# Deferred evacuation of the merge-gate units: the closure that finishes a gate tile and stores it to the `g_d` scratch

A Trainium2 kernel in Tile, reviewed for correctness before it was run.

## The reference

~~~python
import math
import jax, jax.numpy as jnp
from jax import lax
import numpy as np
D_MODEL = 1024
BATCH = 1
SEQ = 1024
DEPTH = 1
SSM_D_INNER = D_MODEL
SSM_HEAD_DIM = 64
SSM_HEADS = SSM_D_INNER // SSM_HEAD_DIM
SSM_GROUPS = 4
SSM_D_STATE = 128
SSM_CONV = 4
SSM_CHUNK = 128
SSM_CONV_DIM = SSM_D_INNER + 2 * SSM_GROUPS * SSM_D_STATE
SB_HEAD_DIM = 128
SB_HEADS = 4
SB_QBLK = 128
NSA_HEAD_DIM = 64
NSA_Q_HEADS = 8
NSA_KV_HEADS = 2
CMP_STRIDE = 16
CMP_LEN = 2 * CMP_STRIDE
SEL_BLOCK = 64
N_SEL = 8
WINDOW = 512
NSA_QBLK = 32
D_FF = 11 * D_MODEL // 4
FFN_CONV = 3
NORM_EPS = 1e-6
NEG = -1e30
BIG = 1e30
IN_SPLIT_SIZES = (SSM_D_INNER, SSM_CONV_DIM, SSM_HEADS, 3 * SB_HEADS * SB_HEAD_DIM,
                  NSA_Q_HEADS * NSA_HEAD_DIM, 6 * NSA_KV_HEADS * NSA_HEAD_DIM, 3 * NSA_Q_HEADS, 3 * D_MODEL)
D_IN = sum(IN_SPLIT_SIZES)
kernel_name = "hybrid_ssd_stickbreak_nsa_block"
def rms_norm(x, w):
    xf = x.astype(jnp.float32)
    y = xf * lax.rsqrt(jnp.mean(xf * xf, axis=-1, keepdims=True) + NORM_EPS)
    return (y * w.astype(jnp.float32)).astype(x.dtype)
def causal_dwconv(x, w, b):
    k, c = w.shape
    out = lax.conv_general_dilated(x, w[:, None, :].astype(x.dtype), window_strides=(1,),
                                   padding=[(k - 1, 0)], dimension_numbers=('NWC', 'WIO', 'NWC'),
                                   feature_group_count=c)
    return out + b.astype(x.dtype)
def masked_softmax(s, mask):
    p = jax.nn.softmax(jnp.where(mask, s, NEG), axis=-1)
    return jnp.where(mask, p, 0.0)
def alibi_slopes(n):
    return jnp.asarray(2.0 ** (-8.0 * np.arange(1, n + 1) / n), dtype=jnp.float32)
def split_points():
    return np.cumsum(np.array(IN_SPLIT_SIZES))[:-1].tolist()
def ssd_chunked(x, dt, a, bmat, cmat):
    bsz, s, h, p = x.shape
    g, n = bmat.shape[2], bmat.shape[3]
    hg = h // g
    nc = s // SSM_CHUNK
    def chunks(t, tail):
        return jnp.moveaxis(t.reshape((bsz, nc, SSM_CHUNK) + tail), 1, 0)
    xc = chunks(x, (g, hg, p))
    dtc = chunks(dt, (g, hg))
    bc = chunks(bmat, (g, n))
    cc = chunks(cmat, (g, n))
    a = a.reshape(g, hg)
    tri = jnp.tril(jnp.ones((SSM_CHUNK, SSM_CHUNK), dtype=bool))[None, :, :, None, None]
    def step(state, inp):
        x_c, dt_c, b_c, c_c = inp
        acum = jnp.cumsum(dt_c * a, axis=1)
        seg = acum[:, :, None] - acum[:, None, :]
        decay = jnp.exp(jnp.where(tri, seg, -jnp.inf))
        cb = jnp.einsum('btgn,bsgn->btsg', c_c, b_c)
        w = cb[..., None] * decay * dt_c[:, None]
        y = jnp.einsum('btsgh,bsghp->btghp', w, x_c)
        y = y + jnp.einsum('btgn,bghpn->btghp', c_c, state) * jnp.exp(acum)[..., None]
        to_end = jnp.exp(acum[:, -1:] - acum) * dt_c
        state = (state * jnp.exp(acum[:, -1])[..., None, None]
                 + jnp.einsum('bsgh,bsghp,bsgn->bghpn', to_end, x_c, b_c))
        return state, y
    state0 = jnp.zeros((bsz, g, hg, p, n), jnp.float32)
    _, ys = lax.scan(step, state0, (xc, dtc, bc, cc))
    return jnp.moveaxis(ys, 0, 1).reshape(bsz, s, h, p)
def ssm_mixer(z, xbc, dt_raw, conv_w, conv_b, dt_bias, a_log, d_skip, norm_w):
    bsz, s, _ = z.shape
    xbc = jax.nn.silu(causal_dwconv(xbc, conv_w, conv_b))
    xs, bm, cm = jnp.split(xbc, [SSM_D_INNER, SSM_D_INNER + SSM_GROUPS * SSM_D_STATE], axis=-1)
    xs = xs.reshape(bsz, s, SSM_HEADS, SSM_HEAD_DIM).astype(jnp.float32)
    bm = bm.reshape(bsz, s, SSM_GROUPS, SSM_D_STATE).astype(jnp.float32)
    cm = cm.reshape(bsz, s, SSM_GROUPS, SSM_D_STATE).astype(jnp.float32)
    dt = jax.nn.softplus(dt_raw.astype(jnp.float32) + dt_bias.astype(jnp.float32))
    a = -jnp.exp(a_log.astype(jnp.float32))
    y = ssd_chunked(xs, dt, a, bm, cm) + d_skip.astype(jnp.float32)[:, None] * xs
    y = y.reshape(bsz, s, SSM_D_INNER) * jax.nn.silu(z.astype(jnp.float32))
    yg = y.reshape(bsz, s, SSM_GROUPS, SSM_D_INNER // SSM_GROUPS)
    yg = yg * lax.rsqrt(jnp.mean(yg * yg, axis=-1, keepdims=True) + NORM_EPS)
    return (yg.reshape(bsz, s, SSM_D_INNER) * norm_w.astype(jnp.float32)).astype(z.dtype)
def stick_breaking_attention(qkv):
    bsz, s, _ = qkv.shape
    q, k, v = [jnp.moveaxis(t.reshape(bsz, s, SB_HEADS, SB_HEAD_DIM), 2, 1)
               for t in jnp.split(qkv, 3, axis=-1)]
    scale = SB_HEAD_DIM ** -0.5
    outs = []
    for i in range(s // SB_QBLK):
        q0 = i * SB_QBLK
        kl = q0 + SB_QBLK
        qb = q[:, :, q0:kl]
        zl = jnp.einsum('bhqd,bhkd->bhqk', qb, k[:, :, :kl]).astype(jnp.float32) * scale
        mask = jnp.arange(kl)[None, :] < (q0 + jnp.arange(SB_QBLK))[:, None]
        ls = jax.nn.log_sigmoid(zl)
        lk = jnp.where(mask, ls - zl, 0.0)
        later = lax.cumsum(lk, axis=3, reverse=True) - lk
        w = jnp.where(mask, jnp.exp(ls + later), 0.0)
        outs.append(jnp.einsum('bhqk,bhkd->bhqd', w.astype(v.dtype), v[:, :, :kl]))
    out = jnp.concatenate(outs, axis=2)
    return out.transpose(0, 2, 1, 3).reshape(bsz, s, SB_HEADS * SB_HEAD_DIM)
def compress_blocks(kraw, pos_emb, w1, w2):
    bsz, s, g, dh = kraw.shape
    chunks = kraw.reshape(bsz, s // CMP_STRIDE, CMP_STRIDE, g, dh)
    blocks = jnp.concatenate([chunks[:, :-1], chunks[:, 1:]], axis=2) + pos_emb[None, None, :, None, :].astype(kraw.dtype)
    blocks = blocks.transpose(0, 1, 3, 2, 4).reshape(bsz, s // CMP_STRIDE - 1, g, CMP_LEN * dh)
    return jax.nn.silu(blocks @ w1) @ w2
def nsa_attention(q, kv, gate, cmp_pos_k, cmp_w1_k, cmp_w2_k, cmp_pos_v, cmp_w1_v, cmp_w2_v):
    bsz, s, _ = q.shape
    g, hg, dh = NSA_KV_HEADS, NSA_Q_HEADS // NSA_KV_HEADS, NSA_HEAD_DIM
    q = q.reshape(bsz, s, g, hg, dh)
    k_cmp, v_cmp, k_sel, v_sel, k_win, v_win = [t.reshape(bsz, s, g, dh) for t in jnp.split(kv, 6, axis=-1)]
    gate = jax.nn.sigmoid(gate.astype(jnp.float32)).reshape(bsz, s, 3, g, hg)
    kc = compress_blocks(k_cmp, cmp_pos_k, cmp_w1_k, cmp_w2_k)
    vc = compress_blocks(v_cmp, cmp_pos_v, cmp_w1_v, cmp_w2_v)
    nc = kc.shape[1]
    cmp_end = jnp.arange(nc) * CMP_STRIDE + CMP_LEN - 1
    nb = s // SEL_BLOCK
    n_sel = min(N_SEL, nb)
    ratio = SEL_BLOCK // CMP_STRIDE
    ks_blk = k_sel.reshape(bsz, nb, SEL_BLOCK, g, dh).transpose(0, 3, 1, 2, 4)
    vs_blk = v_sel.reshape(bsz, nb, SEL_BLOCK, g, dh).transpose(0, 3, 1, 2, 4)
    kw = jnp.pad(k_win, ((0, 0), (WINDOW, 0), (0, 0), (0, 0)))
    vw = jnp.pad(v_win, ((0, 0), (WINDOW, 0), (0, 0), (0, 0)))
    slopes = alibi_slopes(NSA_Q_HEADS).reshape(g, hg)
    scale = dh ** -0.5
    bi = jnp.arange(bsz)[:, None, None, None]
    gi = jnp.arange(g)[None, :, None, None]
    blk_ids = jnp.arange(nb)
    def block(q0):
        qb = lax.dynamic_slice_in_dim(q, q0, NSA_QBLK, axis=1)
        gb = lax.dynamic_slice_in_dim(gate, q0, NSA_QBLK, axis=1)
        tpos = q0 + jnp.arange(NSA_QBLK)
        dist_c = tpos[:, None] - cmp_end[None, :]
        sc = (jnp.einsum('bqghd,bngd->bghqn', qb, kc).astype(jnp.float32) * scale
              - slopes[:, :, None, None] * dist_c.astype(jnp.float32))
        p_cmp = masked_softmax(sc, dist_c >= 0)
        o_cmp = jnp.einsum('bghqn,bngd->bqghd', p_cmp.astype(vc.dtype), vc)
        imp_pad = jnp.pad(p_cmp.sum(axis=2), ((0, 0), (0, 0), (0, 0), (1, 0)))
        imp = (imp_pad.reshape(bsz, g, NSA_QBLK, nb, ratio).sum(axis=-1)
               + jnp.pad(imp_pad[..., ratio::ratio], ((0, 0), (0, 0), (0, 0), (0, 1))))
        cur = tpos // SEL_BLOCK
        forced = ((blk_ids[None, :] == 0) | (blk_ids[None, :] == cur[:, None])
                  | (blk_ids[None, :] == cur[:, None] - 1))
        valid = blk_ids[None, :] * SEL_BLOCK <= tpos[:, None]
        imp = jnp.where(valid, jnp.where(forced, BIG, imp), NEG)
        _, idx = lax.top_k(imp, n_sel)
        ks = ks_blk[bi, gi, idx]
        vs = vs_blk[bi, gi, idx]
        pos = idx[..., None] * SEL_BLOCK + jnp.arange(SEL_BLOCK)
        dist_s = tpos[None, None, :, None, None] - pos
        ss = (jnp.einsum('bqghd,bgqnkd->bghqnk', qb, ks).astype(jnp.float32) * scale
              - slopes[None, :, :, None, None, None] * dist_s[:, :, None].astype(jnp.float32))
        ss = ss.reshape(bsz, g, hg, NSA_QBLK, n_sel * SEL_BLOCK)
        p_sel = masked_softmax(ss, (dist_s >= 0).reshape(bsz, g, 1, NSA_QBLK, n_sel * SEL_BLOCK))
        o_sel = jnp.einsum('bghqm,bgqmd->bqghd', p_sel.astype(vs.dtype),
                           vs.reshape(bsz, g, NSA_QBLK, n_sel * SEL_BLOCK, dh))
        kwb = lax.dynamic_slice_in_dim(kw, q0, WINDOW + NSA_QBLK, axis=1)
        vwb = lax.dynamic_slice_in_dim(vw, q0, WINDOW + NSA_QBLK, axis=1)
        wpos = q0 - WINDOW + jnp.arange(WINDOW + NSA_QBLK)
        dist_w = tpos[:, None] - wpos[None, :]
        wmask = (dist_w >= 0) & (dist_w < WINDOW) & (wpos[None, :] >= 0)
        sw = (jnp.einsum('bqghd,bkgd->bghqk', qb, kwb).astype(jnp.float32) * scale
              - slopes[:, :, None, None] * dist_w.astype(jnp.float32))
        o_win = jnp.einsum('bghqk,bkgd->bqghd', masked_softmax(sw, wmask).astype(vwb.dtype), vwb)
        out = (gb[:, :, 0, :, :, None] * o_cmp + gb[:, :, 1, :, :, None] * o_sel
               + gb[:, :, 2, :, :, None] * o_win)
        return out.astype(q.dtype)
    out = lax.map(block, jnp.arange(0, s, NSA_QBLK))
    return jnp.moveaxis(out, 0, 1).reshape(bsz, s, NSA_Q_HEADS * NSA_HEAD_DIM)
def setup_inputs(seed: int = 0) -> dict:
    key = jax.random.key(seed)
    ks = iter(jax.random.split(key, 40))
    L = DEPTH
    f32 = jnp.float32
    def nrm(shape, scale):
        return jax.random.normal(next(ks), shape, f32) * scale
    def gain(shape):
        return 1.0 + nrm(shape, 0.02)
    dt0 = jnp.exp(jax.random.uniform(next(ks), (L, SSM_HEADS), f32)
                  * (math.log(0.1) - math.log(1e-3)) + math.log(1e-3))
    dt_bias = dt0 + jnp.log(-jnp.expm1(-dt0))
    a_log = jnp.log(jax.random.uniform(next(ks), (L, SSM_HEADS), f32, minval=1.0, maxval=16.0))
    return {
        "x": nrm((BATCH, SEQ, D_MODEL), 1.0),
        "pre_mix_norm": gain((L, D_MODEL)),
        "w_in": nrm((L, D_MODEL, D_IN), D_MODEL ** -0.5),
        "ssm_conv_w": nrm((L, SSM_CONV, SSM_CONV_DIM), SSM_CONV ** -0.5),
        "ssm_conv_b": nrm((L, SSM_CONV_DIM), 0.01),
        "ssm_dt_bias": dt_bias,
        "ssm_a_log": a_log,
        "ssm_d": 1.0 + nrm((L, SSM_HEADS), 0.1),
        "ssm_norm": gain((L, SSM_D_INNER)),
        "cmp_pos_k": nrm((L, CMP_LEN, NSA_HEAD_DIM), 0.02),
        "cmp_w1_k": nrm((L, CMP_LEN * NSA_HEAD_DIM, NSA_HEAD_DIM), (CMP_LEN * NSA_HEAD_DIM) ** -0.5),
        "cmp_w2_k": nrm((L, NSA_HEAD_DIM, NSA_HEAD_DIM), NSA_HEAD_DIM ** -0.5),
        "cmp_pos_v": nrm((L, CMP_LEN, NSA_HEAD_DIM), 0.02),
        "cmp_w1_v": nrm((L, CMP_LEN * NSA_HEAD_DIM, NSA_HEAD_DIM), (CMP_LEN * NSA_HEAD_DIM) ** -0.5),
        "cmp_w2_v": nrm((L, NSA_HEAD_DIM, NSA_HEAD_DIM), NSA_HEAD_DIM ** -0.5),
        "w_br_ssm": nrm((L, SSM_D_INNER, D_MODEL), SSM_D_INNER ** -0.5),
        "w_br_sb": nrm((L, SB_HEADS * SB_HEAD_DIM, D_MODEL), (SB_HEADS * SB_HEAD_DIM) ** -0.5),
        "w_br_nsa": nrm((L, NSA_Q_HEADS * NSA_HEAD_DIM, D_MODEL), (NSA_Q_HEADS * NSA_HEAD_DIM) ** -0.5),
        "w_out": nrm((L, D_MODEL, D_MODEL), D_MODEL ** -0.5),
        "post_mix_norm": gain((L, D_MODEL)),
        "pre_ffn_norm": gain((L, D_MODEL)),
        "ffn_w_up": nrm((L, D_MODEL, 2 * D_FF), D_MODEL ** -0.5),
        "ffn_conv_w": nrm((L, FFN_CONV, 2 * D_FF), FFN_CONV ** -0.5),
        "ffn_conv_b": nrm((L, 2 * D_FF), 0.01),
        "ffn_w_down": nrm((L, D_FF, D_MODEL), D_FF ** -0.5),
        "post_ffn_norm": gain((L, D_MODEL)),
    }
def reference(x, pre_mix_norm, w_in, ssm_conv_w, ssm_conv_b, ssm_dt_bias, ssm_a_log, ssm_d, ssm_norm,
              cmp_pos_k, cmp_w1_k, cmp_w2_k, cmp_pos_v, cmp_w1_v, cmp_w2_v,
              w_br_ssm, w_br_sb, w_br_nsa, w_out, post_mix_norm, pre_ffn_norm,
              ffn_w_up, ffn_conv_w, ffn_conv_b, ffn_w_down, post_ffn_norm):
    bsz, s, _ = x.shape
    for l in range(DEPTH):
        h = rms_norm(x, pre_mix_norm[l])
        proj = h @ w_in[l]
        z, xbc, dt_raw, sb_qkv, nsa_q, nsa_kv, nsa_gate, merge_gate = jnp.split(proj, split_points(), axis=-1)
        y_ssm = ssm_mixer(z, xbc, dt_raw, ssm_conv_w[l], ssm_conv_b[l], ssm_dt_bias[l],
                          ssm_a_log[l], ssm_d[l], ssm_norm[l])
        y_sb = stick_breaking_attention(sb_qkv)
        y_nsa = nsa_attention(nsa_q, nsa_kv, nsa_gate, cmp_pos_k[l], cmp_w1_k[l], cmp_w2_k[l],
                              cmp_pos_v[l], cmp_w1_v[l], cmp_w2_v[l])
        gm = jax.nn.sigmoid(merge_gate.astype(jnp.float32)).reshape(bsz, s, 3, D_MODEL)
        mixed = (gm[:, :, 0] * (y_ssm @ w_br_ssm[l]) + gm[:, :, 1] * (y_sb @ w_br_sb[l])
                 + gm[:, :, 2] * (y_nsa @ w_br_nsa[l])).astype(x.dtype)
        x = x + rms_norm(mixed @ w_out[l], post_mix_norm[l])
        h = rms_norm(x, pre_ffn_norm[l])
        u = causal_dwconv(h @ ffn_w_up[l], ffn_conv_w[l], ffn_conv_b[l])
        gate, val = jnp.split(u, 2, axis=-1)
        f = (jax.nn.gelu(gate, approximate=True) * val) @ ffn_w_down[l]
        x = x + rms_norm(f, post_ffn_norm[l])
    return x
_drawn_inputs = setup_inputs
def setup_inputs(seed=0):
    import zlib
    import numpy as np
    out = dict(_drawn_inputs(seed))
    spreads = {}
    factors = {'ssm_conv_b': 5.428,
     'ssm_norm': 4.659,
     'cmp_pos_k': 64.0,
     'cmp_pos_v': 37.131,
     'post_mix_norm': 3.445,
     'pre_ffn_norm': 3.557,
     'ffn_conv_b': 7.039,
     'post_ffn_norm': 16.854,
     'cmp_w1_k': 4.773,
     'cmp_w2_k': 4.913}
    for name, (base, spread) in spreads.items():
        noise = np.random.default_rng([zlib.crc32(name.encode()), seed]).standard_normal(out[name].shape)
        drawn = base * np.exp(spread * noise) if base else spread * noise
        out[name] = __import__('jax').numpy.asarray(drawn.astype(out[name].dtype))
    for name, factor in factors.items():
        out[name] = (out[name] * factor).astype(out[name].dtype)
    return out
~~~

## The kernel before

This version produced NaN or inf:

~~~text
NonfiniteError: g_d_77 has 65536 nan elements, 100%
~~~

Parts that the change does not touch are left out, as marked.

~~~python
import itertools
from contextlib import ExitStack, nullcontext
from functools import partial
import numpy as np
import concourse.bass as bass
import concourse.tile as tile
from concourse import mybir
from concourse._compat import with_exitstack
F32 = mybir.dt.float32
R32 = mybir.dt.float32r
BF = mybir.dt.bfloat16
AF = mybir.ActivationFunctionType
OP = mybir.AluOpType
AX = mybir.AxisListType.X
PSUM = bass.MemoryType.PSUM
DRAM = bass.MemoryType.DRAM
T = 1024
DM = 1024
EPS = 1e-6
NEG = -1e30
NFF = 22
HEADS_G = 4
SB_SCALE = 128.0 ** -0.5
PV_PRE, PV_FFN, PV_SSM, PV_D, PV_CW, PV_CB, PV_FW, PV_FB, PV_PM, PV_PF = np.cumsum(
    [0, 8, 8, 8, 8, 64, 16, 132, 44, 8]).tolist()
PV_N = PV_PF + 8
C_TI, C_MD, C_ME, C_TS, C_NT, C_SM = [128 * i for i in range(6)]
C_N = 7 * 128
SWAP = 32, 127
# ... lines 30 to 73 left out
def layout(a):
# ... lines 75 to 88 left out
    XB, SB, NQ, NK, NG, MG, DT = 1024, 3088, 4624, 5136, 5904, 5928, 3072
# ... lines 90 to 119 left out
    out.update(
        xT=np.ascontiguousarray(x.T), xr=np.ascontiguousarray(x), wfm=wfm, pv=np.ascontiguousarray(pv),
        hv=np.ascontiguousarray(np.stack([g["ssm_dt_bias"], g["ssm_a_log"]])),
        pos=np.ascontiguousarray(np.tile(np.stack([g["cmp_pos_k"], g["cmp_pos_v"]]).transpose(2, 0, 1), (2, 1, 1))
# ... lines 124 to 132 left out
TM_CHUNKS = [(0, 256), (256, 512), (512, 768), (768, 1064)]
DOWN7 = [6, 10, 14, 18]
DOWN = [(0, 2), (2, 4)]
LAST = [(0, 512), (512, 768), (768, 1024)]
START_GATES = 1
N_GATES = 12
SB_GATES = (12, 14, 16, 18, 22, 24)
SB_LATE = 24
SB_BACK = 3
SB_PIN = 30
NSA_FILL = (2, 0)
NSA_SLOTS = 10
NSA_START = 13
NSA_LAG = 3
NSA_EARLY = 0
NSA_AHEAD = 3, 2
NSA_SWITCH = (10, 2)
MM_LAG = 3
SB_FILL = (2.2, 2.2, 2.2, 2)
SSD_AT = (0, 1, 8, 9)
SSD_AHEAD = 6
SSD_FROM = 1
SSD_FILL = 2, 2
SSD_LATE = 1, 0
SSD_ROWS = {3: [(2, range(4), (0,))], 5: [(3, range(4), (0,))], 7: [(2, range(4), (1,)), (3, range(4), (1,))],
            11: [(2, (4, 5), (0,)), (3, (4, 5), (0,))], 14: [(2, (4, 5), (1,)), (3, (4, 5), (1,))]}
X_FIRST = 16
X_LAST = 20
TM_FIRST = 8
TM_RAW = 5
N_START = 12
W_BUFS = (3, 4, 4)
U_BUFS = 4
U0_BUFS = 6
U1_BUFS = 2
SNAPS = 6
OSQ = 6
ORDER7 = (1, 2, 6, 7, 5, 4, 3)
N_FIRST = 4
SB_SLO = 1
SB_WLO = 0
O_POOL = (0, 2)
H_POOL = (0, 1, 3, 5)
T_AT = 3
Q_ROWS = 4
DECAYS_AT = (2, 1), (2, 6)
CMP_LAG = 5
@with_exitstack
def trunk(ctx: ExitStack, tc: tile.TileContext, A: dict, out: bass.AP, dbg=None):
    nc = tc.nc
    act = nc.scalar.activation
    V, P = nc.vector, nc.gpsimd
# ... lines 185 to 194 left out
    cp = ctx.enter_context(tc.tile_pool(name="const", reuse_waits="tile", bufs=1))
    dram = ctx.enter_context(tc.tile_pool(name="scratch", reuse_waits="tile", bufs=1, space=DRAM))
    wp = ctx.enter_context(tc.tile_pool(name="w", reuse_waits="tile", bufs=1))
    TABLE = "natural_log_exp_and_others"
    nc.scalar.preload_act_table_set(TABLE)
    mixers = ExitStack()
    tp = mixers.enter_context(tc.tile_pool(name="tables", side="right", reuse_waits="tile", bufs=1))
    tab = tp.tile([128, C_N], F32, name="tab")
    pv = cp.tile([128, PV_N], F32, name="pv")
    ones = cp.tile([128, 128], F32, name="ones")
    V.memset(ones, 1.0)
    eps = cp.tile([128, 1], F32, name="eps")
    V.memset(eps, EPS)
    ident = cp.tile([128, 128], F32, name="ident")
    tri_i = tab[:, C_TI:C_TI + 128]
    rtab = tp.tile([128, 256], R32, name="rtab")
# ... lines 211 to 226 left out
    def scratch(name, shape):
        scr[name] = dram.tile(shape, F32, name=name, tag=name)
# ... lines 229 to 235 left out
    def load_w(src, n, tiles=None, raw=None, eng=None):
        if raw is None:
            raw = wp.tile([128, n], F32, name="wraw", bufs=2)
        nc.sync.dma_start(raw, src)
        hi, lo = tiles or (wp.tile([128, n], R32, name="whi", bufs=2), wp.tile([128, n], R32, name="wlo", bufs=2))
# ... lines 241 to 246 left out
    def fm_unit(pool, w, rhs, nk, halves=(0, 1)):
        hi, lo = w
        out = []
        for h in halves:
            ps = pool.tile([128, 512], F32, name="dense", tag="dense")
# ... lines 252 to 257 left out
    def lows_last(pool, w, rhs, nk, h):
        hi, lo = w
        ps = pool.tile([128, 512], F32, name="dense", tag="dense")
# ... lines 261 to 266 left out
    def half_unit(pool, w, rhs, nk, h, out):
        ps = pool.tile([128, 512], F32, name="dense", tag="dense")
# ... lines 269 to 288 left out
    hp = hx.enter_context(tc.tile_pool(name="hT", reuse_waits="tile", bufs=1))
    h_hi = hp.tile([128, 8, T], R32, name="h_hi")
    h_lo = hp.tile([128, 8, T], R32, name="h_lo")
    psd = st1.enter_context(tc.tile_pool(name="psd", reuse_waits="tile", bufs=2, space=PSUM))
    psa = st1.enter_context(tc.tile_pool(name="psa", reuse_waits="tile", bufs=1, space=PSUM))
    first_ps = psd.tile([128, 512], F32, name="dense", tag="dense")
# ... lines 295 to 299 left out
    PS_BUFS = dict(s=2, t=2, o=1, b=1)
    def ps_(tag, dt=F32):
        return psa.tile([128, 512], dt, name="ps_" + tag, tag=tag, bufs=PS_BUFS[tag])
# ... lines 303 to 313 left out
    xp = early.enter_context(tc.tile_pool(name="xt", side="right", reuse_waits="tile", bufs=1))
    wx0 = early.enter_context(tc.tile_pool(name="wx0", side="right", reuse_waits="tile", bufs=2))
    ev = early.enter_context(tc.tile_pool(name="ev", side="right", reuse_waits="tile", bufs=2))
    x_pools, x_turn = [(xp, X_FIRST)], itertools.count()
    def x_t(dt=R32):
        pool, n = x_pools[X_FIRST <= next(x_turn) < X_FIRST + X_LAST]
        return pool.tile([128, 512], dt, name="x", bufs=n)
    start = ExitStack()
    tmw = start.enter_context(tc.tile_pool(name="tm_w", side="right", reuse_waits="tile", bufs=1))
    n1 = ExitStack()
    n1p = n1.enter_context(tc.tile_pool(name="n1", side="right", reuse_waits="tile", bufs=1))
    def tm_raw(ci, p, tmw, queue=nc.sync):
        n = 2 * (TM_CHUNKS[ci][1] - TM_CHUNKS[ci][0])
        raw = tmw.tile([128, 512 if ci < 2 else 592], F32, name="traw", bufs=TM_RAW if ci < 2 else 2)[:, :n]
        loads.append(queue.dma_start(raw, A[f"wtm{ci}"][p]))
        return raw
    def tm_part(ci, p, eng, tmw, queue=nc.sync, raw=None):
# ... lines 331 to 334 left out
        hi = tmw.tile([128, w], R32, name="thi", bufs=bufs)[:, :n]
        lo = tmw.tile([128, w], R32, name="tlo", bufs=bufs)[:, :n]
# ... lines 337 to 352 left out
    pre = cp.tile([128, 8], F32, name="pre")
# ... lines 354 to 358 left out
    def row_load(t):
        name = ("uhi", "uhi", "ulo", "ulo", "uf0", "uf1", "wraw", "uhi")[t]
        x = wx0.tile([128, DM], F32, name=name, bufs=2 if name in ("uhi", "ulo") else 1)
# ... lines 362 to 387 left out
    stats = [n1p.tile([128, 4], F32, name="stat", bufs=2) for _ in range(2)]
# ... lines 389 to 422 left out
    def ps_d():
        return psd.tile([128, 512], F32, name="dense", tag="dense")
    def factor(h, between=()):
        rt, v = [n1p.tile([128, 4], F32, name=f"r{n}", bufs=2) for n in "tv"]
# ... lines 427 to 429 left out
        rb = n1p.tile([128, 4, 128], F32, name="rb")
# ... lines 431 to 441 left out
    def q_tile(name):
        return wx0.tile([128, DM], F32, name=name).rearrange("p (n t) -> p n t", n=2)
# ... lines 444 to 451 left out
    def first_rows():
        rows.append(factor_rows(rb, ps_s))
        for k in range(3):
            norm(0, k)
        chunk_weights(1, 3)
        norm(0, 3)
        for t in (6, 7):
            square(t)
        late.append(factor(1))
        norm(0, 4)
        row0 = ev.tile([128, 512], F32, name="o")
        pin(V.tensor_copy(row0, rows[0]))
        rows.append(row0)
    def second_rows():
        rows.insert(1, factor_rows(late[0], ps_s))
    in_order[0] = all_in_order[0] = True
    first_split()
    for p in range(2):
        chunk_weights(1, p)
    first = q_units(0, tm0, 0, (ps_t, ps_t))
    for t in range(4):
        square(t)
    rb = factor(0, [partial(chunk_weights, 1, 2)])
    for t in (4, 5):
        square(t)
    second = q_units(1, tm1, 0, (ps_d, ps_d), {(Q_ROWS, 0): first_rows, (7, 1): second_rows})
    qs = [q_tile("ulo"), q_tile("uhi")]
    for n, ps in enumerate(first):
        q_out(qs[0], n, ps)
    for k in range(8):
        norm(1, k)
        high(1, k)
        if k > 1:
            low(1, k - 2)
        if k > 2:
            high(0, k - 3)
    for n, ps in enumerate(second):
        q_out(qs[1], n, ps)
    for h in range(2):
        for n in range(2):
            pin(P.tensor_tensor(qs[h][:, n], qs[h][:, n], rows[2], op=OP.mult))
        q_store(h, 0, qs[h])
    for k in (6, 7):
        low(1, k)
    for k in range(5, 8):
        norm(0, k)
        high(0, k)
    for k in range(8):
        low(0, k)
    pss = q_units_behind(0, tm0, 1, (ps_o, ps_b), 2)
    qs.append(q_tile("ulo"))
    for n, ps in enumerate(pss):
        q_out(qs[2], n, ps)
    q_store(0, 1, qs[2])
    all_in_order[0] = False
    pss = q_units(1, tm1, 1, (ps_t, ps_t))
    qs.append(q_tile("uhi"))
    for n, ps in enumerate(pss):
        q_out(qs[3], n, ps)
    q_store(1, 1, qs[3])
    n1.close()
    def token_major(ci, ws, evict, banks=(ps_t, ps_s) * 4, together=1, ts=range(8)):
        for t0 in ts[::together]:
            pss = [banks[t]() for t in range(t0, t0 + together)]
            for k in range(8):
                for t, ps in enumerate(pss, t0):
                    tm_products(ps, ci, ws, t, k)
            for t, ps in enumerate(pss, t0):
                evict(t, ps)
    U_CMP, U_SB, U_SSM, U_GATE = 0, 2, 14, 38
    def unit_steps(u, evict, eng=None):
        w = load_w(A["wfm"][u], 1024, eng=eng)
        for h in range(2):
            ps, = fm_unit(psd, w, h_rhs, 8, halves=(h,))
            evict(h, ps)
            yield
    put_off = []
    def fine_steps(u, evict):
        w = load_w(A["wfm"][u], 1024)
        for h in range(2):
            out = []
            for _ in half_unit(psd, w, h_rhs, 8, h, out):
                yield
                if put_off:
                    put_off.pop(0)()
            evict(h, out[0])
    class Fill:
        def __init__(self, *gens):
            self.g = itertools.chain(*gens)
        def take(self, n):
            for _ in itertools.islice(self.g, n):
                pass
        def rest(self):
            for _ in self.g:
                pass
    turn = [1]
    sb_ends = []
    def weights7(wx, src0, src1, n, eng=P, piece=1024):
        def rest(lo, x, hi):
            for c in range(0, x.shape[-1], piece):
                s = slice(c, min(c + piece, x.shape[-1]))
                eng.tensor_tensor(lo[:, s], x[:, s], fl(hi[:, s]), op=OP.subtract)
        raws = []
        for m, src in enumerate((src0, src1)):
            raw = (wx if turn[0] % 3 == 2 else wp).tile([128, 1024], F32, name="wraw", bufs=1 + (turn[0] % 3 < 2))[:, :2 * n]
            turn[0] += 1
            nc.sync.dma_start(raw, src)
            raws.append(raw)
        a11, a12, a21, a22 = [r[:, s] for r in raws for s in (slice(0, n), slice(n, 2 * n))]
        whi, wlo = [wp.tile([128, 1024], R32, name=f"w{x}", bufs=2)[:, :2 * n] for x in ("hi", "lo")]
        ahi, alo = [wx.tile([128, 512], R32, name=f"a{x}", bufs=1)[:, :n] for x in ("hi", "lo")]
        act(whi, raws[0], AF.Copy)
        rest(wlo, raws[0], whi)
        f31, f24 = [wx.tile([128, 1024], F32, name=f"uf{x}", bufs=1)[:, :2 * n] for x in range(2)]
        (h31, l31), (h24, l24) = [[wx.tile([128, 1024], R32, name=f"u{x}")[:, :2 * n] for x in ("hi", "lo")]
                                  for _ in range(2)]
        u3, u1, u2, u4 = [x[:, s] for x in (f31, f24) for s in (slice(0, n), slice(n, 2 * n))]
        eng.tensor_tensor(u1, a21, a22, op=OP.add)
        eng.tensor_tensor(u2, u1, a11, op=OP.add)
        eng.tensor_tensor(u4, u2, a12, op=OP.add)
        act(h24, f24, AF.Copy)
        rest(l24, f24, h24)
        eng.tensor_tensor(u3, a11, a21, op=OP.add)
        act(h31, f31, AF.Copy)
        rest(l31, f31, h31)
        act(ahi, a22, AF.Copy)
        rest(alo, a22, ahi)
        lo, up = slice(0, n), slice(n, 2 * n)
        return {1: (whi[:, lo], wlo[:, lo]), 2: (whi[:, up], wlo[:, up]), 3: (h24[:, up], l24[:, up]),
                4: (ahi, alo), 5: (h31[:, up], l31[:, up]), 6: (h24[:, lo], l24[:, lo]), 7: (h31[:, lo], l31[:, lo])}
    def product(ps, w, rhs, q, first):
        hi, lo = w[q]
        for k, b in enumerate(rhs[q]):
            s = slice(k * 128, (k + 1) * 128)
            for n, (x, y) in enumerate(((hi, b[0]), (hi, b[1]), (lo, b[0]))):
                mm(ps, x[:, s], y, start=first and k == 0 and n == 0, stop=k == len(rhs[q]) - 1 and n == 2,
                   skip_group_check=True)
    def combos(b11, b12, b21, b22, eng):
        eng.tensor_tensor(b22, b12, b22, op=OP.subtract)
        eng.tensor_tensor(b12, b11, b12, op=OP.subtract)
        eng.tensor_tensor(b11, b22, b11, op=OP.subtract)
        eng.tensor_tensor(b21, b11, b21, op=OP.add)
    def gates(j0, j1, steps=unit_steps):
        for j in range(j0, j1):
            def evict(h, ps):
                e = gp.tile([128, 512], F32, name="gate_e")
                def end():
                    act(e, e, AF.Exp, scale=-1.0)
                    nc.sync.dma_start(g_d[j * 128:(j + 1) * 128, hs(h)], e)
                act(e, ps, AF.Exp, scale=-1.0)
                put_off.extend((partial(act, e, e, AF.Ln, bias=1.0), end))
            yield from steps(U_GATE + j, evict)
        while put_off:
            put_off.pop(0)()
    start.close()
    in_order[0] = False
    gp = hx.enter_context(tc.tile_pool(name="gp", reuse_waits="tile", bufs=2))
    with behind(columns_in, highs[-1], lows[-1]):
        Fill(gates(0, START_GATES, partial(unit_steps, eng=V))).rest()
    x_pools.append((early.enter_context(tc.tile_pool(name="xu", side="right", reuse_waits="tile", bufs=1)), X_LAST))
    s_d = scratch("s_d", [24 * 128, T])
    def ssm_units():
        wx = wx0
        rhs = {q: [None] * 4 for q in range(1, 8)}
        with behind(columns_in, highs[-1], lows[-1]):
            first_w = weights7(wx, A["wfm"][U_SSM], A["wfm"][U_SSM + 1], 512, V)
        turn[0] = 2
        for k in range(4):
            b = [xs[h][k + n] for n in (0, 4) for h in range(2)]
            with behind(lows[-1]):
                combos(*b, V)
            for q, n, h in ((1, 0, 0), (2, 4, 0), (3, 4, 1)):
                rhs[q][k] = h_rhs(k + n, h)
            for q, t in zip((6, 5, 4, 7), b):
                rhs[q][k] = t
        for q in (6, 7, 5, 4):
            for k in range(4):
                t, hi, lo = rhs[q][k], x_t(), x_t()
                act(hi, t, AF.Copy)
                lows.append(V.tensor_tensor(lo, t, fl(hi), op=OP.subtract))
                rhs[q][k] = hi, lo
        with behind(columns_in):
            nc.sync.dma_start(tab, A["c_tab"][:, 128:])
        tc.keep_in_program_order(V.tensor_copy(rtab, tab[:, C_TS:C_TS + 256]))
        ends = ps_b()
        def snap(ps):
            t = x_t(F32)
            act(t, ps, AF.Copy)
            return t
        for q, m in [(q, m) for q in range(4) for m in ((0, 2, 1) if q < 3 else (0, 1, 2))]:
            u0 = 6 * q + 2 * m
            halos = [ends[:, 4 * n:4 * n + 4] for n in ((2, 3) if m else (0, 1))]
            def evict(n, h, ps):
                o = ev.tile([128, 512], F32, name="o")
                if m < 2:
                    cu = q * 4 + 2 * m + n
                    conv(o, h, ps, [pvc(PV_CW, 4 * cu + 3 - d) for d in range(4)], pvc(PV_CB, cu), halos[n])
                act(o, o if m < 2 else ps, AF.Silu)
                nc.sync.dma_start(s_d[(u0 + n) * 128:(u0 + n + 1) * 128, hs(h)], o)
            with behind(columns_in, highs[-1], lows[-1]) if q == 0 else nullcontext():
                w = weights7(wx, A["wfm"][U_SSM + u0], A["wfm"][U_SSM + u0 + 1], 512,
                             *((V,) if u0 == 4 else (P, 256))) if u0 else first_w
            x, y, z, v = ps_d(), ps_s(), ps_t(), ps_o()
            product(x, w, rhs, 1, True)
            s1 = snap(x)
            product(y, w, rhs, 2, True)
            V.tensor_tensor(y, y, s1, op=OP.add)
            evict(0, 0, y)
            product(x, w, rhs, 6, False)
            s2 = snap(x)
            product(z, w, rhs, 7, True)
            product(x, w, rhs, 5, False)
            s3 = snap(x)
            product(v, w, rhs, 4, True)
            V.tensor_tensor(s2, z, s2, op=OP.subtract)
            V.tensor_tensor(v, v, s2, op=OP.add)
            evict(1, 0, v)
            V.tensor_tensor(z, z, s3, op=OP.subtract)
            evict(1, 1, z)
            product(x, w, rhs, 3, False)
            evict(0, 1, x)
    ssm_units()
    tc.keep_in_program_order(nc.scalar.preload_act_table_set(TABLE))
    early.close()
    both = ExitStack()
    keep = both.enter_context(tc.tile_pool(name="keep", side="right", reuse_waits="tile", bufs=1))
    dte = keep.tile([128, 2, 8, 16], F32, name="dte")
    dta = keep.tile([128, 8, 16], F32, name="dta")
    acu = keep.tile([128, 8, 16], F32, name="acu")
    eac = keep.tile([128, 8, 16], F32, name="eac")
    eend = keep.tile([128, 8, 16], F32, name="eend")
    ac_d = dram.tile([3, 8, 16, 128], BF, name="ac_d", tag="ac_d")
    sel = keep.tile([128, 8], BF, name="sel")
    V.tensor_tensor(sel, ident[:, 0:8], ident[:, 8:16], op=OP.add)
    V.tensor_tensor(sel, sel, ident[:, 16:24], op=OP.add)
    ident_b = keep.tile([128, 128], BF, name="ident_b")
    V.tensor_copy(ident_b, ident)
    nsa = ExitStack()
    nsa_stage(nc, tc, nsa, locals())
    nsa.close()
    hd = both.enter_context(tc.tile_pool(name="sb_ssd", side="right", reuse_waits="tile", bufs=2))
    def row_t(dt=F32):
        return hd.tile([128, 512], dt, name="row", bufs=26)
    def ssm_rows(q, ns, row=row_t, halves=(0, 1)):
        for h, n in itertools.product(halves, ns):
            r = ssm[q].setdefault(n, [])
            assert len(r) == h
            r.append(row())
            nc.sync.dma_start(r[h], s_d[(6 * q + n) * 128:(6 * q + n + 1) * 128, hs(h)])
    ssm = [{} for _ in range(4)]
    sb = ExitStack()
    sb_stage(nc, tc, sb, locals())
    sb.close()
    hx.close()
    st2 = ExitStack()
    lop = st2.enter_context(tc.tile_pool(name="lo", reuse_waits="tile", bufs=1))
    third = both.enter_context(tc.tile_pool(name="third", side="right", reuse_waits="tile", bufs=2))
    def third_t(dt=F32):
        return third.tile([128, 512], dt, name="third", bufs=16)
    def lo_t(dt=R32):
        return lop.tile([128, 512], dt, name="lo", bufs=16)
    part, ys, begun, weights = {}, {}, set(), {}
    ssd = ExitStack()
    ssd_stage(nc, tc, ssd, locals())
    ssd.close()
    tail_stage(nc, tc, st2, locals())
    st2.close()
class L:
    def __init__(self, d):
        self.__dict__.update(d)
def nsa_stage(nc, tc, es, env):
    E = L(env)
    A, act, V, P, mm, tr, fl = E.A, E.act, E.V, E.P, E.mm, E.tr, E.fl
    ident, ps_s, ps_t, ps_o, ps_b, ps_tb = E.ident, E.ps_s, E.ps_t, E.ps_o, E.ps_b, E.ps_tb
    kp = es.enter_context(tc.tile_pool(name="nsa_k", reuse_waits="tile", bufs=1))
    V_hi = kp.tile([128, 8, 2, 2, 65], R32, name="V_hi")
    V_lo = kp.tile([128, 8, 2, 2, 65], R32, name="V_lo")
    one = E.ones[:, 0:32].rearrange("p (t a g) -> p t a g", t=8, a=2)
    V.tensor_copy(V_hi[:, :, :, :, 64], one)
    V.tensor_tensor(V_lo[:, :, :, :, 64], one, one, op=OP.subtract)
    sg = kp.tile([128, 8, 24], F32, name="sg")
    KC = [kp.tile([128, 128], F32, name=f"KC{g}") for g in range(2)]
    VC = [kp.tile([128, 128], F32, name=f"VC{g}") for g in range(2)]
    fa = kp.tile([128, 8, 2, 16], F32, name="fa")
    nc.sync.dma_start(fa.rearrange("p a b c -> p (a b c)"), A["c_fa"])
    some = kp.tile([128, 5], F32, name="some")
    nc.sync.dma_start(some, A["c_some"])
    ident_b = E.ident_b
    edges = kp.tile([128, 640], F32, name="edges")
    V.memset(edges[:, 128:512], 0.0)
    V.tensor_copy(edges[:, 0:128], E.tab[:, C_ME:C_ME + 128])
    V.tensor_copy(edges[:, 512:640], E.tab[:, C_MD:C_MD + 128])
    MMs = [kp.tile([128, 128], BF, name=f"MM{n}", bufs=1) for n in range(2)]
    augs = [kp.tile([128, 128], BF, name=f"aug{n}", bufs=1) for n in range(3)]
    for x in MMs + augs:
        P.memset(x, 0.0)
    Q1s = [kp.tile([128, 512], R32, name=f"Q1_{n}", bufs=1) for n in range(5)]
# ... lines 749 to 752 left out
    tmw = start.enter_context(tc.tile_pool(name="tm_w2", side="right", reuse_waits="tile", bufs=1))
    early = ExitStack()
    wk = early.enter_context(tc.tile_pool(name="nsa_w", side="right", reuse_waits="tile", bufs=1))
    dtr = wk.tile([128, 8, 40], F32, name="dtr")
# ... lines 757 to 763 left out
    ck = ck_.enter_context(tc.tile_pool(name="cmp", reuse_waits="tile", bufs=1))
    pos = ck.tile([128, 2, 2, 8, 2], F32, name="pos")
    nc.sync.dma_start(pos.rearrange("p s b l q -> p (s b l q)"), A["pos"])
    half = [slice(0, 64), slice(64, 128)]
    qh_d, ql_d = [E.dram.tile([512, T], F32, name=n, tag=n) for n in ("qh_d", "ql_d")]
    for g, h, n in itertools.product(range(2), range(2), range(2)):
        r, c = slice((2 * g + n) * 128, (2 * g + n + 1) * 128), E.hs(h)
        x, hi, lo = [ck.tile([128, 512], dt, name=f"q{m}", bufs=2) for m, dt in zip("xhl", (F32, R32, R32))]
# ... lines 772 to 776 left out
    for s in range(2):
        w1 = ck.tile([128, 16, 64], F32, name="w1", bufs=2)
        nc.sync.dma_start(w1.rearrange("p l o -> p (l o)"), A["w1"][s])
        w2 = ck.tile([64, 2, 64], F32, name="w2", bufs=2)
        for d in range(2):
            nc.sync.dma_start(w2[:, d, :], A["w2"][s])
        kk = [ck.tile([128, 8, 128], F32, name=f"kk{b}", bufs=1) for b in range(2)]
# ... lines 784 to 794 left out
        e = ck.tile([128, 64], F32, name="ce", bufs=2)
# ... lines 796 to 799 left out
        ht = ck.tile([64, 2, 2, 64], F32, name="ht", bufs=2)
# ... lines 801 to 817 left out
    kt = ks_.enter_context(tc.tile_pool(name="nsa_kt", side="right", reuse_waits="tile", bufs=1))
    kg = es.enter_context(tc.tile_pool(name="nsa_kg", reuse_waits="tile", bufs=1))
    K1 = [kg.tile([128, T], R32, name=f"K1_{a}") for a in range(2)]
    K2 = [kg.tile([128, T], R32, name=f"K2_{a}") for a in range(2)]
    kx_ = ExitStack()
    kx = kx_.enter_context(tc.tile_pool(name="nsa_kx", reuse_waits="tile", bufs=1))
    k_d = [E.dram.tile([2, 128, T], F32, name=f"k_d{a}", tag=f"k_d{a}") for a in range(2)]
    for a in range(2):
        augf = kx.tile([128, T], F32, name="augf", bufs=1)
# ... lines 827 to 840 left out
    for h in range(2):
        for a, p in enumerate(pks[h]):
            hi, lo = [kt.tile([128, 512], R32, name=f"k{n}", bufs=2) for n in "hl"]
# ... lines 844 to 854 left out
    qa = [wk.tile([2, 2, 512], x, name=f"qa{n}") for n, x in enumerate((F32, R32))]
    nc.sync.dma_start(qa[0], A["c_qa"])
    V.tensor_copy(qa[1], qa[0])
    qa_d = E.dram.tile([2, 2, 512], F32, name="qa_d", tag="qa_d")
    nc.sync.dma_start(qa_d, fl(qa[1]))
    hv = wk.tile([128, 2, 16], F32, name="hv")
    nc.sync.dma_start(hv, bass.AP(tensor=A["hv"].tensor, offset=A["hv"].offset, ap=[[0, 128], [16, 2], [1, 16]]))
    dz = wk.tile([128, 8, 16], F32, name="dz")
    V.tensor_tensor(dz, dtr[:, :, 0:16], hv[:, 0:1, :].to_broadcast([128, 8, 16]), op=OP.add)
    da = wk.tile([128, 8, 16], F32, name="da")
# ... lines 865 to 868 left out
    ea = wk.tile([128, 16], F32, name="ea")
# ... lines 870 to 874 left out
    wk = es.enter_context(tc.tile_pool(name="nsa_q", reuse_waits="tile", bufs=2))
    def compressed(g, i):
        qT = wk.tile([128, 2, 128], F32, name="qT", bufs=3)
# ... lines 878 to 880 left out
        Q2 = wk.tile([128, 512], R32, name="Q2", bufs=5)
# ... lines 882 to 891 left out
        bias = wk.tile([128, 256], F32, name="cbias")
        nc.sync.dma_start(bias, A["c_bias"][g * 8 + i])
        p = wk.tile([128, 4, 64], F32, name="cp")
# ... lines 895 to 897 left out
        m4 = wk.tile([128, 8], F32, name="m4")
# ... lines 899 to 907 left out
        if i >= 4:
            imp = wk.tile([128, 64], F32, name="imp")
            V.tensor_reduce(imp, p.rearrange("p h n -> p n h"), axis=AX, op=OP.add)
            im = wk.tile([128, 16], F32, name="im")
# ... lines 912 to 916 left out
            top = wk.tile([128, 8], F32, name="top")
            V.max(top, im)
            left = wk.tile([128, 16], F32, name="left")
# ... lines 920 to 927 left out
        pT = wk.tile([128, 2, 128], F32, name="pT", bufs=1)
# ... lines 929 to 934 left out
        y = wk.tile([128, 4, 64], F32, name="yacc", bufs=5)
# ... lines 936 to 945 left out
    def maxima(g, i):
        Q1 = res[g, i][0]
        k0s = (0, max(0, i - 4))
        mx = wk.tile([128, 4, 2, 2], F32, name="mx")
# ... lines 950 to 971 left out
        MM = MMs[i % 2]
# ... lines 973 to 981 left out
    def attend():
        run = []
        def score(g, i, a, kb):
# ... lines 985 to 989 left out
            w = wk.tile([128, 4, 128], F32, name="wT", bufs=W_BUFS[0])
# ... lines 991 to 997 left out
            hi = wk.tile([128, 512], R32, name="wT_hi", bufs=W_BUFS[1])
            lo = wk.tile([128, 512], R32, name="wT_lo", bufs=W_BUFS[2])
# ... lines 1000 to 1003 left out
        def value(w, g, i, a, kb):
# ... lines 1005 to 1011 left out
            if kb == i:
                oT = wk.tile([128, 512], F32, name="oT", bufs=2)
                act(oT[:65], po[0][:65], AF.Copy)
                later.append((1, lambda: merge(oT, g, i, a)))
        def merge(oT, g, i, a):
# ... lines 1017 to 1021 left out
            f = wk.tile([128, 4], F32, name="of")
# ... lines 1023 to 1028 left out
        def finish(g, i, y):
# ... lines 1030 to 1033 left out
            yT = wk.tile([128, 2, 128], F32, name="yT", bufs=1)
# ... lines 1035 to 1050 left out
    def decays():
# ... lines 1052 to 1065 left out
        ac = wk.tile([128, 128], F32, name="ac", bufs=1)
        act(ac, ps[:, 384:512], AF.Copy, scale=-1.0)
        for n in range(3):
            b = wk.tile([128, 128], BF, name="ab", bufs=3)
# ... lines 1070 to 1131 left out
def sb_stage(nc, tc, es, env):
    E = L(env)
# ... lines 1134 to 1136 left out
    wks = [es.enter_context(tc.tile_pool(name=f"sb_w{c}", reuse_waits="tile", bufs=2)) for c in range(2)]
    def project(h, res):
# ... lines 1139 to 1150 left out
        def ev_v(c, ps):
# ... lines 1152 to 1156 left out
            pt = E.psd.tile([128, 512], F32, name="dense", tag="dense")
# ... lines 1158 to 1164 left out
    def chain(h, c, ps_z, ps_out, q_hi, q_lo, k_hi, k_lo, v_hi, v_lo):
        def tl(nm, dt=F32, bufs=None):
            return wks[c].tile([128, 512], dt, name=nm, bufs=bufs)
# ... lines 1168 to 1273 left out
def ssd_stage(nc, tc, es, env):
    E = L(env)
    A, act, V, P, mm, tr, fl = E.A, E.act, E.V, E.P, E.mm, E.tr, E.fl
    ident, ps_s, ps_t, ps_o, ps_b, pvc = E.ident, E.ps_s, E.ps_t, E.ps_o, E.ps_b, E.pvc
    y1p = es.enter_context(tc.tile_pool(name="ssd_y1", reuse_waits="tile", bufs=1))
    wk = es.enter_context(tc.tile_pool(name="ssd_w", reuse_waits="tile", bufs=2))
    yb = [es.enter_context(tc.tile_pool(name="ssd_y0", reuse_waits="tile", bufs=1)), y1p]
    def ac_t(q):
        ac = E.hd.tile([128, 1024], BF, name="row", bufs=26)[:, :512]
# ... lines 1283 to 1285 left out
    def ce_t():
        return wk.tile([128, 4, 128], F32, name="ce", bufs=3)
    def scan(q, x0, x1, B, C):
# ... lines 1289 to 1293 left out
        def front(c):
# ... lines 1295 to 1297 left out
            dec = wk.tile([128, 4, 128], F32, name="dec", bufs=3)
# ... lines 1299 to 1313 left out
            if c == 0:
                states.append(wk.tile([128, 4, 64], F32, name="state"))
            xd = wk.tile([128, 2, 4, 64], F32, name="xd", bufs=4)
            Bc = wk.tile([128, 128], F32, name="Bc", bufs=3)
# ... lines 1318 to 1354 left out
        def sums(h, zs):
# ... lines 1356 to 1358 left out
            r = wk.tile([128, 4], F32, name="r")
# ... lines 1360 to 1398 left out
    def fetch(k0, h):
        out = []
        for k in range(4):
            hi, lo = [yb[h].tile([128, 512], R32, name="y", bufs=8) for n in range(2)]
# ... lines 1403 to 1410 left out
    def sb_rows(h):
        out = []
        for k in range(4):
            hi, lo = [yb[h].tile([128, 512], R32, name="y", bufs=8) for n in range(2)]
# ... lines 1415 to 1421 left out
    def two_units(br, j0):
        raw = E.wp.tile([128, 1024], F32, name="wraw", bufs=2)
        hi, lo = [E.wp.tile([128, 1024], R32, name=f"w{n}", bufs=2) for n in ("hi", "lo")]
# ... lines 1425 to 1531 left out
def tail_stage(nc, tc, es, env):
    E = L(env)
    A, act, V, P, mm, tr, fl, pvc = E.A, E.act, E.V, E.P, E.mm, E.tr, E.fl, E.pvc
    load_w, fm_unit = E.load_w, E.fm_unit
    mp = es.enter_context(tc.tile_pool(name="hi", reuse_waits="tile", bufs=1))
    def hi_t(dt=R32):
        return mp.tile([128, 512], dt, name="hi", bufs=16)
# ... lines 1539 to 1542 left out
    bt = br.enter_context(tc.tile_pool(name="br", reuse_waits="tile", bufs=4))
    E.st1.close()
    psd = es.enter_context(tc.tile_pool(name="psd2", reuse_waits="tile", bufs=6, space=PSUM))
    psn = es.enter_context(tc.tile_pool(name="psn", reuse_waits="tile", bufs=2, space=PSUM))
    order = [(j, 0) for j in range(4)] + [(j, 1) for j in (2, 3, 0, 1)]
    order += [(j0 + m, h) for j0 in (4, 6) for h in range(2) for m in range(2)]
    for j, h in order:
        if h == 0 and j in E.begun:
            e = E.part[h, j]
        else:
            e = bt.tile([128, 512], F32, name="ge")
# ... lines 1554 to 1565 left out
    up_ = es.enter_context(tc.tile_pool(name="up", side="right", reuse_waits="tile", bufs=U_BUFS))
    op2 = es.enter_context(tc.tile_pool(name="o", reuse_waits="tile", bufs=1))
    def x_t(dt=R32):
        return op2.tile([128, 512], dt, name="x", bufs=26)
    op = ExitStack()
    ow = op.enter_context(tc.tile_pool(name="ow", reuse_waits="tile", bufs=2))
    rows, w_o = [], {}
    for h in range(2):
        o = [x_t(F32) for _ in range(8)]
        rows.append(o)
        def sumsq(sums, src, eng=V):
            sq = ow.tile([128, 512], F32, name="osq", bufs=OSQ)
# ... lines 1578 to 1584 left out
        def rstd(*sums):
            ps = psn.tile([128, 512], F32, name="psn", tag="psn")
# ... lines 1587 to 1607 left out
        if h == 1:
            sums.append(psn.tile([128, 512], F32, name="psn", tag="psn"))
        for j in range(8):
            x = ow.tile([128, 512], F32, name="ox", bufs=8)
# ... lines 1612 to 1617 left out
            else:
                sq = ow.tile([128, 512], F32, name="osq", bufs=OSQ)
# ... lines 1620 to 1623 left out
        r = rstd(ss, st) if h == 0 else factor(sums[0], ow.tile([128, 512], F32, name="osq", bufs=OSQ))
# ... lines 1625 to 1638 left out
    wx = wx_.enter_context(tc.tile_pool(name="wx", reuse_waits="tile", bufs=2))
    fw = es.enter_context(tc.tile_pool(name="ffn", side="right", reuse_waits="tile", bufs=1))
    def bank():
        return psd.tile([128, 512], F32, name="dense", tag="dense")
    def snap(ps):
        s = up_.tile([128, 512], F32, name="snap", bufs=SNAPS)
# ... lines 1645 to 1648 left out
    def conv(u, h, ps, st):
# ... lines 1650 to 1652 left out
        st[s, h] = up_.tile([128, 512], F32, name=f"u{s}", bufs=(U0_BUFS, U1_BUFS)[s])
# ... lines 1654 to 1657 left out
    halos = psn.tile([128, 512], F32, name="psn", tag="psn")
# ... lines 1659 to 1681 left out
    def combine(p, b11, b12, b21, b22):
        t7, t6, t4 = [up_.tile([128, 512], F32, name="snap", bufs=SNAPS) for _ in range(3)]
# ... lines 1684 to 1708 left out
    def early7(src0, src1):
        a11, a12, a21, a22 = [up_.tile([128, 512], F32, name="snap", bufs=SNAPS) for _ in range(4)]
        for t, src, h in ((a21, src1, 0), (a22, src1, 1), (a11, src0, 0), (a12, src0, 1)):
            nc.sync.dma_start(t, src[:, hs(h)])
        ahi, alo = [wx.tile([128, 512], R32, name=f"a{x}", bufs=1) for x in ("hi", "lo")]
        f31, f24 = [wx.tile([128, 1024], F32, name=f"uf{x}", bufs=1) for x in range(2)]
        (h31, l31), (h24, l24) = [[wx.tile([128, 1024], R32, name=f"u{x}") for x in ("hi", "lo")] for _ in range(2)]
# ... lines 1716 to 1726 left out
        def rest():
            whi, wlo = [E.wp.tile([128, 1024], R32, name=f"w{x}", bufs=2) for x in ("hi", "lo")]
# ... lines 1729 to 1735 left out
    def up_pair(f, rhs, between=None, w=None):
# ... lines 1737 to 1739 left out
        v = psn.tile([128, 512], F32, name="psn", tag="psn")
# ... lines 1741 to 1795 left out
    def split_to(hi, lo, src, by_psum=False):
        nc.sync.dma_start(fl(lo), src)
        whole = fl(lo)
        if by_psum:
            whole = psn.tile([128, 512], F32, name="psn", tag="psn")
# ... lines 1801 to 1818 left out
    def down7(c, sets, w0=None):
        def product2(ps, q, n, first):
            hi, lo = w[q]
            for k in range(2):
                s = slice((2 * n + k) * 128, (2 * n + k + 1) * 128)
                b = sets[k][q]
                for m, (x, y) in enumerate(((hi, b[0]), (hi, b[1]), (lo, b[0]))):
                    mm(ps, x[:, s], y, start=first and k == 0 and m == 0, stop=k == 1 and m == 2,
                       skip_group_check=True)
        end = None
        for d in range(2):
            w = weights(c, d) if d or c else w0
            x, y, z = [[bank(), bank()] for _ in range(3)]
            for q, ps, start, h, m, op in ((1, x, True, 0, 0, OP.add), (2, y, True, 0, 0, OP.add),
# ... lines 1833 to 1835 left out
                for n in range(2):
                    product2(ps[n], q, n, start)
                    a = acc[h][4 * d + 2 * n + m]
                    end = V.tensor_tensor(a, a, ps[n], op=op)
        return end
    def m_chunk(f0, nf):
        return {(f, h): m_split(f, h) for h in range(2) for f in range(f0, f0 + nf)}
    def down_first(f0, nf, ms):
        n = nf * 128
        for j in range(8):
            raw = E.wp.tile([128, 1024], F32, name="wraw", bufs=2)[:, :n]
            nc.sync.dma_start(raw, A["wdn0"][j])
            hi, lo = [up_.tile([128, n], R32, name=f"f{x}", bufs=2) for x in ("hi", "lo")]
# ... lines 1849 to 1867 left out
    for c in range(len(DOWN7)):
        if c:
            sets = m_sets(c)
        end = down7(c, sets, w7)
        if c == 2:
            late = end
    last = len(DOWN) - 1
    f0, nf = DOWN[last]
    ms = [[None, None] for _ in range(nf)]
    ws = []
    def w_split(j, place):
        ws.append(load_w(A[f"wdn{last}"][j], 512, place, up_.tile([128, 512], F32, name="snap", bufs=SNAPS)))
# ... lines 1880 to 1888 left out
    x1p = es.enter_context(tc.tile_pool(name="x1", reuse_waits="tile", bufs=1))
    x1s = [x1p.tile([128, 8, 512], F32, name=f"x1_{h}") for h in range(2)]
# ... lines 1891 to 1894 left out
    def norm_rows(ss, W):
        n = W // 128
        ps, r = [psn.tile([128, 512], F32, name="psn", tag="psn") for _ in range(2)]
        for m in range(n):
            mm(ps[:, m:m + 1], ss[:, m * 128:(m + 1) * 128], E.ones[:, 0:1], start=True, stop=True)
        rt = fw.tile([128, 4], F32, name="rt", bufs=2)
        E.rsqrt_mean(rt[:, :n], ps[:, 4:4 + n], ps[:, :n], DM)
        rb = up_.tile([128, 512], F32, name="u1", bufs=U1_BUFS)
# ... lines 1903 to 1906 left out
    def start_norm(h, s, ss):
        W = s.stop - s.start
# ... lines 1909 to 1914 left out
    TM = LAST[-1][0]
# ... lines 1916 to 1925 left out
    def finish(ss):
# ... lines 1927 to 1931 left out
        rt = fw.tile([128, 4], F32, name="rt", bufs=2)
        E.rsqrt_mean(rt[:, :2], ss[:, 4:6], ss[:, :2], DM)
        for b, c in corners[-1:] + corners[:-1]:
            x, p = x1t[b, c], at[b, c]
            if (b, c) == corners[-1]:
                y = up_.tile([128, 512], F32, name="snap", bufs=SNAPS)
# ... lines 1938 to 1942 left out
    for s0, s1 in LAST:
        h = s0 // 512
        s = slice(s0 - h * 512, s1 - h * 512)
        W = s1 - s0
        wide, sqs = s1 == T, []
        if wide:
            ss = psn.tile([128, 512], F32, name="psn", tag="psn")
        else:
            ss = up_.tile([128, 512], F32, name="u0", bufs=U0_BUFS)
# ... lines 1952 to 1956 left out
        for j in range(8):
# ... lines 1958 to 1967 left out
            if wide or j > 0:
                sq = up_.tile([128, 512], F32, name="snap", bufs=SNAPS)
# ... lines 1970 to 1985 left out
def kernel(**inputs):
# ... lines 1987 to 1991 left out
    A = {k: nc.dram_tensor("in_" + k, v.shape, mybir.dt.from_np(v.dtype), kind="ExternalInput").ap()
         for k, v in arrays.items()}
    out = nc.dram_tensor("out_0_dram", (DM * T,), F32, kind="ExternalOutput").ap()
# ... lines 1995 to 2001 left out
~~~

## The change

The merge gates are projected 128 rows at a time, turned into sigmoids as exp, ln(1+·), exp, and stored in the DRAM scratch `g_d` for the branch merge. To keep ScalarE free between matmul steps, only the first Exp runs when a half unit leaves PSUM. The Ln, and the final Exp with its store, are queued in `put_off` and emitted one at a time during later steps. Each queued `end` now carries the row-block index of the unit that made it, so a store emitted during the next unit still goes to its own rows.

~~~diff
--- before.py
+++ after.py
@@ -594,9 +594,9 @@
     def gates(j0, j1, steps=unit_steps):
         for j in range(j0, j1):
             def evict(h, ps):
                 e = gp.tile([128, 512], F32, name="gate_e")
-                def end():
+                def end(j=j):
                     act(e, e, AF.Exp, scale=-1.0)
                     nc.sync.dma_start(g_d[j * 128:(j + 1) * 128, hs(h)], e)
                 act(e, ps, AF.Exp, scale=-1.0)
                 put_off.extend((partial(act, e, e, AF.Ln, bias=1.0), end))
~~~

## The check

The check is the build for the chip, then a run in the instruction-level simulator with its race detector on. The run must end, and the outputs must be finite and agree with the reference within bounds. The ways it can end:

A. it passes
B. a data race: two accesses to the same memory (SBUF, PSUM or DRAM) that nothing orders, a PSUM bank conflict among them
C. a semaphore race: a wait that different increments can meet, or an increment or clear that is not ordered with a wait and can change what the wait sees
D. deadlock or hang: instructions wait on each other for ever, whether the build finds the cycle, the simulator stops, or the run times out
E. NaN or inf turns up in an output or on the way
F. wrong values: finite, but they differ from the reference by more than the check allows
G. a read of memory that was never written or still holds another tile's data, or an access out of bounds
H. the build refuses the kernel: no space, an operand or instruction that the hardware rules do not allow, or a check of the builder such as low-precision accumulation
I. the chip stops the program with an error

## The review, before the run

**What failed before.** `end` read `j` from the frame of the generator `gates`. `fine_steps` pops one entry after each yield of `half_unit`. Unit j's half 0 is evicted and its two entries drain while half 1 of the same unit runs, so `j` is still right. Half 1 is evicted last. Its entries drain while unit j+1 runs, and the store goes to rows `(j+1)*128`. The next unit's half 1 shifts in the same way, and the last one is drained by `while put_off` with the final `j`. So `(j0, 1)` of each multi-unit call is never written. That block is 128 × 512 = 65536 elements, the count in the NaN message, and 100% of it is unwritten.

**Does `def end(j=j)` bind the right value?** The default is evaluated when `evict` runs. `evict` is called only inside `yield from steps(U_GATE + j, evict)`, while the loop is still at that unit. `put_off.pop(0)()` passes no arguments, so the default stands. Safe.

**Other captured names.** `h` is a parameter of `evict`, and `e` is a local of that call, so both are fresh per half. `ps` is consumed at once by `act(e, ps, AF.Exp, scale=-1.0)`, so no PSUM bank is held by a queued entry. Safe.

**Coverage of `g_d`.** Units 0..23 by two halves make 48 blocks. `gates(0, START_GATES, ...)` covers unit 0: `unit_steps` never pops, but the trailing loop drains four entries with `j` equal to 0. The remaining ranges presumably follow `N_GATES = 12` and `SB_GATES` up to 24. Each block now has exactly one writer. The callers are not shown. A `Fill` that is never run past its last yield would leave its last half unwritten, because the final `evict` and the drain come after the last yield. The reported NaN needs no such cause.

**Queue order.** Entries are appended as Ln then `end`, and popped from the front, so every tile sees Exp, Ln, Exp, store. Sharing `put_off` with other users of `fine_steps` changes when entries run, not their order.

**Slots of `gate_e`.** `gp` has `bufs=2`. Under `fine_steps` a half unit is 24 products (8 k by 3 hi/lo terms). `half_unit` is hidden, but two yields are enough to drain the two entries before the next eviction. Unit 0 uses two tiles for two slots. The earlier version had the same tiles and ACT work and got through the build and as far as reading `g_d`. The edit adds no tile and no ACT instruction, so a new slot cycle is unlikely.

**Ordering of DRAM accesses.** `g_d` is a tile of the scratch pool, so Tile tracks its writes and reads. The edit removes false overlapping writes between neighbouring units and adds the true write-to-read edge for the lost block. The store reads `e` after the Exp, and slot reuse waits for the DMA. No manual semaphore is involved.

**Bounds.** `j*128:(j+1)*128` ends at 24·128 for j = 23, the size needed for 3·1024 gate channels. `hs(h)` is unchanged.

**Numerics.** exp(−ln(1+exp(−x))) is the sigmoid. exp(−x) stays far from fp32 overflow for projections of order one. The Trainium skill's "ScalarE: Activation LUTs" page puts exp and ln together in `natural_log_exp_and_others`, the set that is preloaded here and again after the Silu work.

**Least trust.** The hidden code after the failing read (branch merge, FFN, final norms) has not been shown to run in this version. The hidden `Fill` calls that must exhaust every `gates` generator come next. Wrong gates in the old version would have spoiled later values in any case, so that run says nothing about the final comparison. Nothing visible suggests a second fault.

Chances: A 0.83, B 0.03, C 0.01, D 0.02, E 0.04, F 0.05, G 0.01, H 0.01, I 0.00.

Forecast: A.

## The result

The version passed the check. It also gave the right result on a Trainium2 chip.

## Why

**What the two runs show.** The earlier version stopped with `NonfiniteError: g_d_77 has 65536 nan elements, 100%`. The later one differs only in `def end(j=j):`, and it passed. The pair therefore decides that the row index used by the deferred store was the fault, and that binding it early is enough.

**How the index went wrong.** `end` runs late: `put_off.extend((partial(act, e, e, AF.Ln, bias=1.0), end))` queues it. Two places in the printed code pop it: `put_off.pop(0)()` inside `fine_steps`, and the drain loop after `for j in range(j0, j1)`. Without the default, `j` is looked up in the frame of `gates` when `end` runs.

Take a range of two units, j0 and j0+1, both run through `fine_steps`, with the hidden `half_unit` yielding at least twice per half.
- The entries of (j0, half 0) are popped while half 1 of j0 is multiplied, so `j` is still j0 and the store is right.
- The entries of (j0, half 1) are queued by the last statement of that unit. The generator ends without a pop, `for j` moves on, and the pop comes during unit j0+1. The store goes to the rows of j0+1.
- The last half is drained after the loop with `j` equal to j0+1, and it overwrites that block with its own data.

Block (j0, 1) then has no writer. It is 128 rows by 512 columns, which is 65536 elements, all NaN in a simulator that fills unwritten memory with NaN. That matches the message in count and in percentage.

In a longer range the middle half-1 blocks would also have held the previous unit's finite gates. No run shows this, because the NaN stopped the earlier version first.

**Why the default holds.** `def end(j=j)` is executed inside `evict`, which is called from `yield from steps(U_GATE + j, evict)` while the loop stands at that unit. `put_off.pop(0)()` passes no argument, so the stored value is used. `h` is a parameter of `evict` and `e` a local of that call, so neither needed the same treatment. Making `e` or `h` a variable that outlives the call would have exposed tiles or halves to the same kind of fault (not run).

**Order on one tile.** The first Exp is issued at eviction. Ln and `end` enter the list in that order and leave from the front, and `end` issues the last Exp before the store. A pop from the back would have stored first and applied Ln afterwards (not run).

**Slots and PSUM.** `gp` has `bufs=2`. The edit adds no tile and no instruction; it changes only the destination rows of some stores. The PSUM operand is read by the immediate `act(e, ps, AF.Exp, scale=-1.0)`, so no queued entry holds a bank.

**Coverage and order in DRAM.** With `j` fixed per closure, each (j, h) that a `gates` range covers gets one store once its generator is run to the end, and `g_d` is a scratch tile whose reads Tile orders behind its writes. The drain loop after each range issues the last half even though no further step pops it. Dropping that loop would leave those entries to later steps, or unissued (not run).

**Not settled.** The message does not say which block was read or which range left it unwritten. The later callers of `gates`, the body of `half_unit` and the readers of `g_d` are not printed, so their counts rest on the passing run.

## On a chip

The check's race detector counts a PSUM bank conflict as a data race, so the pass also speaks to the collisions that the Trainium skill's "PSUM — Partial Sum Buffer" page says end with an error status and wrong data. The version also gave the right result on a Trainium2 chip, which supports this for the run made. What the earlier version's unwritten block would have held on a chip was not run, and nothing shown settles it.

## The review in hindsight

The forecast was right. The deciding step was the trace of the queue against the loop variable: "Half 1 is evicted last. Its entries drain while unit j+1 runs, and the store goes to rows `(j+1)*128`." From this the review derived the single block without a writer and matched its 128 × 512 size to the 65536 NaN elements. It then asked when the default is evaluated and checked `h`, `e` and `ps` separately, which shows that `j` was the only name bound too late.

One statement is too broad. "The edit removes false overlapping writes between neighbouring units" holds only for the last half-1 block of a range. In the middle of a range the old store simply shifted by one unit and each block still had one writer. The forecast does not depend on this.

The reserve about callers that are not printed was fair, and the run closed it.

## What to carry to other kernels

When work is queued as a closure and issued later, list every name it reads and ask whether the enclosing loop or generator can advance before it runs; bind such names when the closure is made. Trace the last item of one trip into the next trip, because items queued and drained within the same trip come out right and hide the fault. A NaN count equal to exactly one store's block, at 100%, may point to a destination that no store reached, so count writers per block before suspecting the arithmetic.
